# A change to a kernel

A Trainium2 kernel in raw Bass. Each change is traced through the code before it is run; then its result is given, and at the end why.

## The inputs

From the reference program:

~~~python
D_MODEL = 2048
BATCH = 1
SEQ = 256
DEPTH = 2
N_MIXERS = 2
N_HEADS = 16
HEAD_DIM = D_MODEL // N_HEADS
D_FF = 4 * D_MODEL
CONV_WIDTH = 3
Q_BLOCK = 128
N_ATTN_LAYERS = (DEPTH + 1) // 2
N_CONV_LAYERS = DEPTH // 2
N_MOD = 6
DEEPNORM_ALPHA = (2.0 * DEPTH) ** 0.25
DEEPNORM_BETA = (8.0 * DEPTH) ** -0.25
LN_EPS = 1e-5
MOD_INIT_SCALE = 0.1
kernel_name = "hybrid_stickbreak_shortconv_deepnorm_adaln"
_drawn_inputs = setup_inputs
def setup_inputs(seed: int = 0) -> dict:
    key = jax.random.key(seed)
    ks = jax.random.split(key, 20)
    d, f = D_MODEL, D_FF
    nrm = jax.random.normal
    x = nrm(ks[0], (BATCH, SEQ, d), jnp.float32)
    c = nrm(ks[1], (BATCH, d), jnp.float32)
    mod_w = nrm(ks[2], (DEPTH, d, N_MOD * d), jnp.float32) * (d ** -0.5) * MOD_INIT_SCALE
    mod_b = nrm(ks[3], (DEPTH, N_MOD * d), jnp.float32) * 0.01
    ln_g = 1.0 + 0.02 * nrm(ks[4], (DEPTH, 2, d), jnp.float32)
    ln_b = 0.02 * nrm(ks[5], (DEPTH, 2, d), jnp.float32)
    v_col_scale = jnp.concatenate([jnp.ones((2 * d,), jnp.float32),
                                   jnp.full((d,), DEEPNORM_BETA, jnp.float32)])
    attn_w_qkv = nrm(ks[6], (N_ATTN_LAYERS, d, 3 * d), jnp.float32) * (d ** -0.5) * v_col_scale
    attn_w_o = nrm(ks[7], (N_ATTN_LAYERS, d, d), jnp.float32) * (d ** -0.5) * DEEPNORM_BETA
    conv_w_in = nrm(ks[8], (N_CONV_LAYERS, d, 3 * d), jnp.float32) * (d ** -0.5)
    conv_w = nrm(ks[9], (N_CONV_LAYERS, CONV_WIDTH, d), jnp.float32) * (CONV_WIDTH ** -0.5)
    conv_b = nrm(ks[10], (N_CONV_LAYERS, d), jnp.float32) * 0.01
    conv_w_out = nrm(ks[11], (N_CONV_LAYERS, d, d), jnp.float32) * (d ** -0.5) * DEEPNORM_BETA
    mlp_w1 = nrm(ks[12], (DEPTH, d, f), jnp.float32) * (d ** -0.5) * DEEPNORM_BETA
    mlp_b1 = nrm(ks[13], (DEPTH, f), jnp.float32) * 0.01
    mlp_w2 = nrm(ks[14], (DEPTH, f, d), jnp.float32) * (f ** -0.5) * DEEPNORM_BETA
    mlp_b2 = nrm(ks[15], (DEPTH, d), jnp.float32) * 0.01
    return {"x": x, "c": c, "mod_w": mod_w, "mod_b": mod_b, "ln_g": ln_g, "ln_b": ln_b,
            "attn_w_qkv": attn_w_qkv, "attn_w_o": attn_w_o,
            "conv_w_in": conv_w_in, "conv_w": conv_w, "conv_b": conv_b, "conv_w_out": conv_w_out,
            "mlp_w1": mlp_w1, "mlp_b1": mlp_b1, "mlp_w2": mlp_w2, "mlp_b2": mlp_b2}
def setup_inputs(seed=0):
    import zlib
    import numpy as np
    out = dict(_drawn_inputs(seed))
    spreads = {}
    factors = {'mod_b': 5.646, 'conv_b': 8.0, 'mlp_b1': 8.0, 'mlp_b2': 5.372}
    for name, (base, spread) in spreads.items():
        noise = np.random.default_rng([zlib.crc32(name.encode()), seed]).standard_normal(out[name].shape)
        drawn = base * np.exp(spread * noise) if base else spread * noise
        out[name] = __import__('jax').numpy.asarray(drawn.astype(out[name].dtype))
    for name, factor in factors.items():
        out[name] = (out[name] * factor).astype(out[name].dtype)
    return out
~~~

## The kernel

This version passes the check below. Parts that the changes do not touch are left out, as marked.

~~~python
from contextlib import ExitStack
import numpy as np
import concourse.bass as bass
from concourse import mybir
F32 = mybir.dt.float32
F32R = mybir.dt.float32r
ALU = mybir.AluOpType
ACT = mybir.ActivationFunctionType
P = 128
CREDIT_RAW = 8
CREDIT_SPLIT = 4
CREDIT_BANKS = 2
# ... lines 13 to 15 left out
def build_trunk(nc, x, c, mod_w, mod_b, ln_g, ln_b, attn_w_qkv, attn_w_o,
                conv_w_in, conv_w, conv_b, conv_w_out, mlp_w1, mlp_b1, mlp_w2, mlp_b2, out):
    _, T, D = x.shape
    DEPTH = mod_w.shape[0]
    FF = mlp_w1.shape[2]
    KT = D // P
    TT = T // P
    HEADS = KT
    GC = 512
    GT = GC // P
    NCH = 8
# ... lines 27 to 29 left out
    SLOTS = 4
# ... lines 31 to 36 left out
    assert DEPTH == 2 and T == 2 * P and KT == 16 and conv_w.shape[1] == 3
    W_O = 3 * NG
    W_MLP = [W_O + NG, 0]
# ... lines 40 to 43 left out
    W_TAIL = [W_O, W_CIN - NG, W_COUT, W_END - NG]
# ... lines 45 to 53 left out
    LEADING = 6
    VISITS = ([(0, g, (0,)) for g in range(LEADING)] + [(0, g, (1,)) for g in range(LEADING)]
              + [(0, g, (0, 1)) for g in range(LEADING, QKV)]
# ... lines 57 to 59 left out
    N_VISITS = len(VISITS)
    QC = QKV * PART_CH
    BANK0 = N_VISITS - W_O
    def goes_on(v):
        return LEADING <= v < 2 * LEADING or QKV + LEADING <= v < N_VISITS
    MODT = UNITS * KT
    RING = 5
    WIDE = 2 * GC
# ... lines 68 to 87 left out
    def gates_split(b):
        return sum(is_gate(i) for i in range(b + 1))
    def reduced(b):
        return sum(not is_gate(i) for i in range(2, b + 1))
    def mods_written(b):
        return 2 * STARTS + sum(not is_gate(i) for i in range(STARTS, b + 1))
    def chained(i):
        if i < START_TILES:
            return i // PAIRS * PART_OPS + 2 * (i % PAIRS + 1)
        return 2 * PART_OPS + i - START_TILES + 1
    def tile_loaded(i):
        return 16 * sum(2 if s < START_TILES else 1 for s in range(i % RING, i + 1, RING))
    def block_chained(b):
        return PART_OPS * (b + 1) if b < 2 else chained(KT * b - 1)
    AHEAD = 4
    N_O, N_HEADS, N_MLP0 = W_O * NCH, W_O * NCH + SLOTS, W_MLP[0] * NCH
    FIRST_STEP = LEADING
    TILES_FIRST = START_TILES
# ... lines 106 to 111 stand in the diff
    TWO_TILES = (10, 13, 16, 18, 30, 36, 42, 48, 54, 60, 66, 71, 76, 81, 86, 90)
    NO_TILES = (19, 20, 21, 22, 23)
    def start_tile(n):
        return PAIRS + (n - 1) * PAIRS // (LEADING - 1)
    def tiles_early(n):
        if n < N_O:
            return 0 if n <= FIRST_STEP or n in NO_TILES else 2 if n in TWO_TILES else 1
        return int(n < N_HEADS + 20)
    TURN_BEHIND = {5: (0,), 6: (1,), 7: (2, 3)}
    H_HIGH_ORDER = [(0, 0), (0, 1), (0, 2), (1, 0), (1, 1), (0, 3), (1, 2), (1, 3)]
    H_LOW_ORDER = [(0, 0), (0, 1), (1, 0), (0, 2), (1, 1), (0, 3), (1, 2), (1, 3)]
    def h_highs(n, t, q):
        return n * TT * NG + H_HIGH_ORDER.index((t, q)) + 1
    def h_lows(n, t, q):
        return n * TT * NG + H_LOW_ORDER.index((t, q)) + 1
    TILES_OF = [tiles_early(n) for n in range(N_MLP0)]
    done = TILES_FIRST + N_HEAD_TILES + sum(TILES_OF)
    for n0, n1, unit in ((N_MLP0 + 8, W_TAIL[1] * NCH + 20, UNITS + SHIFT_F),
                         (W_CIN * NCH + 8, W_COUT * NCH + 20, UNITS + SCALE_F),
                         (W_MLP[1] * NCH + 12, W_MLP[1] * NCH + 160, UNITS + GATE_F)):
        first, last, free = done, block_of(unit) * KT, 0
        TILES_OF += [0] * (n0 - len(TILES_OF))
        while done < last:
            n, now = len(TILES_OF), 0
            wanted = first + (n - n0 + 1) * (last - first) / (n1 - n0)
            while n >= free and done + now < min(wanted, last) and now < 2:
                now += 1
                if (done + now) % KT == 0:
                    b = (done + now) // KT
# ... lines 141 to 143 left out
            done += now
# ... lines 145 to 156 left out
    ctx = ExitStack()
    with ctx:
        def sb(name, shape, dt=F32):
            return ctx.enter_context(nc.sbuf_tensor(name, shape, dt))
        def sem(name):
            return ctx.enter_context(nc.semaphore(name))
        with ExitStack() as early:
            q_t = early.enter_context(nc.sbuf_tensor("q_t", [P, KT, T], F32))
            k_t = early.enter_context(nc.sbuf_tensor("k_t", [P, KT, T], F32))
            v_tok = early.enter_context(nc.sbuf_tensor("v_tok", [P, TT, D], F32))
            early.enter_context(nc.sbuf_tensor("under_res", [P, TT, D], F32))
        with ExitStack() as early:
            early.enter_context(nc.sbuf_tensor("under_hid", [P, 2, KT, T], F32R))
            spare_high = early.enter_context(nc.sbuf_tensor("spare_high", [P, SPARES, CK, GC], F32R))
            spare_low = early.enter_context(nc.sbuf_tensor("spare_low", [P, SPARES, CK, GC], F32R))
        hid_high = sb("hid_high", [P, KT, T], F32R)
        hid_low = sb("hid_low", [P, KT, T], F32R)
        y = sb("y", [P, KT, T])
        res = sb("res", [P, TT, D])
        h_high = sb("h_high", [P, KT, T], F32R)
        h_low = sb("h_low", [P, KT, T], F32R)
        raw = sb("raw", [P, NCH, CK, GC])
        w_high = sb("w_high", [P, SLOTS, CK, GC], F32R)
        w_low = sb("w_low", [P, SLOTS, CK, GC], F32R)
        mod_raw = sb("mod_raw", [P, RING, WIDE])
# ... lines 182 to 187 stand in the diff
        soft = [sig_rows[:, i * ZC:(i + 1) * ZC] for i in range(2)]
        sp = [sig_rows[:, (2 + i) * ZC:(3 + i) * ZC] for i in range(3)]
        gate_high = sb("gate_high", [P, WIDE], F32R)
        with ExitStack() as before_heads:
            gate_low = before_heads.enter_context(nc.sbuf_tensor("gate_low", [P, WIDE], F32R))
        probs = sb("probs", [P, 3, ZC])
        vrow = sig_rows[:, 0:5 * P].rearrange("p (b n) -> p b n", b=5)
        vec = sb("vec", [P, V_ALL])
        mod = sb("mod", [P, DEPTH * MODT])
        cond = sb("cond", [P, 2, KT])
        coef = sb("coef", [P, LNS - 1, 3, KT])
        coef0 = sb("coef0", [P, KT])
# ... lines 200 to 206 stand in the diff
        roots = sb("roots", [P, TT, 3])
# ... lines 208 to 214 stand in the diff
        def turned_sums(b):
            return bank[4], bank[1 if b == HEADS_BLOCK else 7]
        c_ps = bank[5][:, 0:KT]
        def start_ps(v):
            return bank[2 * (v % 2)], bank[2 * (v % 2) + 1]
        def x_in_ps(k):
            return bank[5 + k % GT // 2][:, T * (k % 2):T * (k % 2 + 1)]
        def h0_pieces(b):
            if b == 0:
                return [(slice(k, k + 1), stage[:, 0, k:k + 1]) for k in range(GT // 2)]
            return [(start_tiles(b), stage[:, 0, GT // 2:GT] if b == 1 else stage[:, (b - 1) % 2])]
# ... lines 226 to 231 stand in the diff
        x_in = sem("x_in")
        gate_in = sem("gate_in")
        rows_in = sem("rows_in")
        y_in = sem("y_in")
        consts = sem("consts")
        raw_in = [sem(f"raw_in{j}") for j in range(NCH)]
        mod_in = [sem(f"mod_in{r}") for r in range(RING)]
        raw_used = sem("raw_used")
        high_done = sem("high_done")
        chunk_mult = sem("chunk_mult")
        banks_free = sem("banks_free")
        parts_out = sem("parts_out")
        post_done = sem("post_done")
        rows_done = sem("rows_done")
        half_mult = sem("half_mult")
        rows_turned = sem("rows_turned")
        pads = sem("pads")
        hidden_high = sem("hidden_high")
        squared = sem("squared")
        mod_chain = sem("mod_chain")
        gate_upper = sem("gate_upper")
        gate_split = sem("gate_split")
        mod_sums = sem("mod_sums")
        mod_reduced = sem("mod_reduced")
        mod_done = sem("mod_done")
        gate_done = sem("gate_done")
        turned = sem("turned")
        turned_out = sem("turned_out")
        cond_act = sem("cond_act")
        cond_dve = sem("cond_dve")
        coefs = sem("coefs")
        h_act = sem("h_act")
# ... lines 264 to 271 stand in the diff
        ln_tmp = sem("ln_tmp")
        ln_res = sem("ln_res")
        ln_stat = sem("ln_stat")
        ln_chain = sem("ln_chain")
        root_act = sem("root_act")
        xn_done = sem("xn_done")
        xn_turned = sem("xn_turned")
        x_free = sem("x_free")
        h_high_done = sem("h_high_done")
        h_done = sem("h_done")
        res_done = sem("res_done")
        pre_tmp = sem("pre_tmp")
        out_mean = sem("out_mean")
        out_done = sem("out_done")
        out_dma = sem("out_dma")
        qkv_rows = attn_w_qkv[0].rearrange("(k p) n -> p k n", p=P)
        wo_rows = attn_w_o[0].rearrange("(k p) n -> p k n", p=P)
# ... lines 289 to 295 left out
        g_row, b_row = flat(q_t[:, KT // 2:KT, :]), flat(k_t[:, KT // 2:KT, :])
# ... lines 297 to 336 left out
        block = ctx.enter_context(nc.Block())
        @block.sync
        def _(sp_):
            mod_units = mod_rows[0].rearrange("p k (u n) -> p k u n", n=D)
            def weights(w):
                if w < W_MLP[0]:
                    return wo_rows, 0, (w - W_O) * GC
# ... lines 344 to 353 left out
            def load_chunk(n):
                if n < N_O:
# ... lines 356 to 365 left out
            def load_tiles(i0, i1):
                for i in range(i0, i1):
# ... lines 368 to 376 left out
                    elif b < QUARTERS:
# ... lines 378 to 388 left out
            for n in range(1, LEADING):
                load_tiles(start_tile(n), start_tile(n + 1))
                load_chunk(n)
            load_tiles(start_tile(LEADING), START_TILES)
# ... lines 393 to 396 left out
                m = n - 1 if n < QC - 1 else n - AHEAD
                if FIRST_STEP <= m and (n < QC - 1 or n >= QC - 2 + AHEAD):
                    load_tiles(TILE_AT[m], TILE_AT[m] + TILES_OF[m])
            heads0 = TILE_AT[N_HEADS] - N_HEAD_TILES
            for i in range(AHEAD):
                load_chunk(N_HEADS + AHEAD + i)
                load_tiles(heads0 + i * N_HEAD_TILES // AHEAD, heads0 + (i + 1) * N_HEAD_TILES // AHEAD)
            load_tiles(TILE_AT[N_HEADS], TILE_AT[N_HEADS + AHEAD])
            for n in range(N_HEADS + 2 * AHEAD, N_CHUNKS):
                load_chunk(n)
                load_tiles(TILE_AT[n - AHEAD], TILE_AT[n - AHEAD + 1])
            o_rows = out[0].rearrange("(t p) d -> p t d", p=P)
            for t in range(TT):
                for q in range(NG):
                    sp_.wait_ge(out_done, NG * t + q + 1)
                    sp_.dma_start(o_rows[:, t, cols(q)], res[:, t, cols(q)]).then_inc(out_dma, 16)
            sp_.wait_ge(out_dma, 16 * NG * TT)
# ... lines 414 to 438 stand in the diff
                ins.then_inc(coefs, 1)
                pool.wait_ge(coefs, n_coef[0])
            def coefficients(n):
                half = n % 2
                g = vec[:, V_LNG + n * KT:V_LNG + (n + 1) * KT]
                b = vec[:, V_LNB + n * KT:V_LNB + (n + 1) * KT]
                k = coef[:, n]
                nl = (n + 1) // 2
                sh = nl * MODT + (SHIFT_M if half else SHIFT_F) * KT
                sc = sh + KT
                step(pool.tensor_scalar(k[:, SC1], mod[:, sc:sc + KT], 1.0, 1.0, ALU.add, ALU.mult))
                step(pool.tensor_tensor(k[:, A_], k[:, SC1], g, ALU.mult))
                step(pool.tensor_tensor(k[:, B_], k[:, SC1], b, ALU.mult))
                step(pool.tensor_tensor(k[:, B_], k[:, B_], mod[:, sh:sh + KT], ALU.add))
            need = [SCALE_F, UNITS + SCALE_M, UNITS + SCALE_F]
            for n in range(LNS - 1):
                pool.wait_ge(mod_done, mods_written(block_of(need[n])))
# ... lines 456 to 461 left out
        def _(act):
# ... lines 463 to 477 left out
            act.nop().then_inc(banks_free, CREDIT_BANKS)
            act.wait_ge(c_turned, 1)
            act.activation(cond[:, 0, :], c_ps, ACT.Exp, scale=-1.0).then_inc(cond_act, 1)
            act.wait_ge(turned, 5)
            act.activation(vec[:, 0:V_CW], bank[7][:, 0:V_CW], ACT.Copy).then_inc(turned_out, 1)
            act.activation(vec[:, V_CW:V_ALL], bank[6][:, 0:V_ALL - V_CW], ACT.Copy).then_inc(turned_out, 1)
# ... lines 484 to 493 left out
            def load_later(n, g):
                if g == 1:
                    load_gate(n + 1)
                elif n % 2 == 0 and g > 1:
# ... lines 498 to 500 left out
                    b = GATE_AT[n]
                    act.wait_ge(mod_chain, block_chained(b))
                    if gates_split(b) > 1:
                        act.wait_ge(mod_sums, previous_gate(b) + 1)
                    act.activation(gate_high[:, :], mod_acc[:, b % 2, :], ACT.Copy).then_inc(gate_upper, 1)
                act.wait_ge(raw_in[n % NCH], n // NCH * 16 + 16)
                act.wait_ge(chunk_mult, free_after(n) + 1 + CREDIT_SPLIT)
                act.activation(chunk_slots(n)[0], raw[:, n % NCH], ACT.Copy).then_inc(high_done, 1)
            def highs(w, late=None, first=SLOTS):
                for j in range(first, NCH):
                    high(w * NCH + j)
                    if late and j == SLOTS:
                        late()
                for j in range(SLOTS):
                    high((w + 1) * NCH + j)
                act.wait_ge(chunk_mult, w * NCH + (CREDIT_SPLIT + NCH))
            def soft_log(s):
                e = soft[s % 2]
# ... lines 519 to 525 stand in the diff
                act.activation(e, e, ACT.Ln, bias=1.0).then_inc(att_l, 1)
            def visit_banks(v):
                r, g, _ = VISITS[v]
                if g >= QK:
                    rows = v_tok[:, :, cols(g - QK)]
                    return [(start_ps(v)[t][:, :], rows[:, t, :]) for t in range(TT)]
                rows = flat((q_t, k_t)[g // NG][:, g % NG * GT:(g % NG + 1) * GT, :])
                return [(start_ps(v)[b][:, :], rows[:, b * 2 * T:(b + 1) * 2 * T]) for b in range(2)]
            def take_out(v):
                act.wait_ge(chunk_mult, LAST_CHUNK[v] + 1 + CREDIT_SPLIT)
                r, g, _ = VISITS[v]
                for src, dst in visit_banks(v):
                    ins = act.activation(dst, src, ACT.Copy,
                                         scale=ZSCALE if r == QUARTERS - 1 and g < NG else 1.0)
                ins.then_inc(parts_out if goes_on(v + 2) else banks_free, 1)
            def put_back(v):
                act.wait_ge(parts_out, sum(goes_on(u) for u in range(2, v + 1)))
                for dst, src in visit_banks(v):
                    ins = act.activation(dst, src, ACT.Copy)
                ins.then_inc(banks_free, 1)
            def make_h0(b):
                act.wait_ge(cond_dve, b + 4)
                act.wait_ge(turned, 5 + max(b, 1))
                for ks, rows in h0_pieces(b):
                    for t in range(ks.start, ks.stop):
                        act.activation(rows[:, t - ks.start, :], x_in_ps(t), ACT.Identity,
                                       scale=coef0[:, t:t + 1], bias=mod[:, t:t + 1]).then_inc(h_act, 1)
                    act.wait_ge(h_act, ks.stop)
                    act.activation(h_high[:, ks, :], rows, ACT.Copy).then_inc(h0_high, 1)
            visit_at = {n + SLOTS: v for v, n in LAST_CHUNK.items()}
# ... lines 556 to 566 stand in the diff
                    if goes_on(v + 2):
                        put_back(v + 2)
                if n == LEADING + 2:
                    make_h0(1)
                high(n)
                if n % QC == QC - 1 and n // QC + 1 < QUARTERS:
                    make_h0(n // QC + 2)
                if n == QC:
                    load_gate(0)
            def empty(par, dst):
                act.activation(dst(0), bank[2 * par][:, :], ACT.Copy)
                act.activation(dst(1), bank[2 * par + 1][:, :], ACT.Copy).then_inc(banks_free, 1)
            def copy_rows(par, dst):
                act.activation(dst[:, 0, :], bank[2 * par][:, :], ACT.Copy)
                act.activation(dst[:, 1, :], bank[2 * par + 1][:, :], ACT.Copy).then_inc(rows_done, 1)
# ... lines 582 to 595 stand in the diff
                output_high(o)
            def make_h(n, t, q):
                i = (n * TT + t) * NG + q
                act.wait_ge(xn_turned, i + 1)
                if t:
                    act.wait_ge(h_done, h_lows(n, 0, q))
                elif n:
                    act.wait_ge(h_done, h_lows(n - 1, 1, q))
                for m in range(GT):
                    k = q * GT + m
                    ins = act.activation(turned_h(q)[:, m, :], x_ps[i % NG][:, m * P:(m + 1) * P], ACT.Identity,
                                         scale=coef[:, n, A_, k:k + 1], bias=coef[:, n, B_, k:k + 1])
                ins.then_inc(x_free, 1)
            def make_h_high(n, t, q):
                act.wait_ge(x_free, (n * TT + t) * NG + q + 1)
                act.activation(h_high[:, q * GT:(q + 1) * GT, toks(t)], turned_h(q), ACT.Copy).then_inc(h_high_done, 1)
            def make_both(n, t, q):
                make_h(n, t, q)
                make_h_high(n, t, q)
            def root(n, t):
# ... lines 616 to 620 left out
                act.activation(r, r, ACT.Exp, scale=-0.5).then_inc(root_act, 1)
# ... lines 622 to 659 left out
            def turned_hidden(layer, f, g):
# ... lines 661 to 664 left out
                for m in range(GT):
                    at = f * KT + g * GT + b1 + m
                    ins = act.activation(feat[:, m, :], bank[2 * (g % 2) + m // 2][:, T * (m % 2):T * (m % 2 + 1)],
                                         ACT.Relu, bias=vec[:, at:at + 1])
                ins.then_inc(banks_free, 1)
                act.wait_ge(banks_free, w + BANK0 + CREDIT_BANKS + 1)
# ... lines 671 to 704 left out
        def _(dve):
# ... lines 706 to 714 left out
            def add_tiles(i0, i1):
                for i in range(i0, i1):
# ... lines 717 to 719 left out
                    if b == 0:
                        part, pair = divmod(i, PAIRS)
                        sums = [mod_acc[:, part, 0:GC], mod_acc[:, part, GC:WIDE]]
                        for a in range(2):
                            k = 2 * pair + a
                            if pair == 0:
                                dve.tensor_scalar(sums[a], rows[:, a * GC:(a + 1) * GC], cond[:, 1, k:k + 1], None,
                                                  ALU.mult).then_inc(mod_chain, 1)
                            else:
                                dve.wait_ge(mod_chain, chained(i - 1) - 1 + a)
                                dve.scalar_tensor_tensor(out=sums[a], in0=rows[:, a * GC:(a + 1) * GC],
                                                         scalar=cond[:, 1, k:k + 1], in1=sums[a],
                                                         op0=ALU.mult, op1=ALU.add).then_inc(mod_chain, 1)
                        if pair == PAIRS - 1:
                            dve.wait_ge(mod_chain, chained(i))
                            dve.tensor_tensor(sums[0], sums[0], sums[1], ALU.add).then_inc(mod_chain, 1)
# ... lines 736 to 743 left out
            def write_block(b):
                dve.wait_ge(mod_sums, b + 1)
                if not is_gate(b) and b > 1:
                    for i, ps in enumerate(turned_sums(b)):
                        dve.tensor_reduce(sums[:, i * GT:(i + 1) * GT], ps[:, :].rearrange("p (m n) -> p m n", m=GT),
                                          mybir.AxisListType.X, ALU.add).then_inc(mod_reduced, 1)
                    dve.wait_ge(mod_reduced, 2 * reduced(b))
                if b < STARTS:
# ... lines 752 to 754 left out
                    for part, unit in ((0, SHIFT_M), (1, SCALE_M)):
                        t = unit * KT + ks.start
                        dve.tensor_tensor(mod[:, t:t + n], (sums if b > 1 else mod_ps)[:, n * part:n * (part + 1)],
# ... lines 758 to 770 left out
                dve.tensor_tensor(mod[:, t:t + WT], sums[:, 0:WT], vec[:, V_MODB + t:V_MODB + t + WT],
# ... lines 772 to 782 left out
            def step(n):
                low(n)
                if n in GATE_AT:
                    b = GATE_AT[n]
                    dve.wait_ge(gate_upper, gates_split(b))
                    dve.tensor_tensor(gate_low[:, :], mod_acc[:, b % 2, :], gate_high[:, :].bitcast(F32), ALU.subtract
                                      ).then_inc(gate_split, 1)
                if n in WRITE_AFTER:
                    write_block(WRITE_AFTER[n])
                add_tiles(TILE_AT[n], TILE_AT[n] + TILES_OF[n])
                if n % QC == QC - 1 and n // QC + 1 < QUARTERS:
                    low_h0(n // QC + 2)
            def steps(w, between=None, late=None, late_at=SLOTS, each=None, first=SLOTS):
                for j in range(first, SLOTS + NCH):
                    if between and j == NCH:
                        between()
                    step(w * NCH + j)
                    if late and j == late_at:
                        late()
                    if each:
                        each(j - SLOTS)
            add_tiles(0, PAIRS)
            write_block(0)
            low(0)
            low_h0(0)
            for n in range(1, LEADING):
                add_tiles(start_tile(n), start_tile(n + 1))
                low(n)
            add_tiles(start_tile(LEADING), START_TILES)
            step(LEADING)
# ... lines 813 to 832 stand in the diff
                    softplus(s)
                if s == HEADS_WRITE:
                    write_block(HEADS_BLOCK)
                add_tiles(head_tile, head_tile + HEAD_TILES.get(s, 0))
                head_tile += HEAD_TILES.get(s, 0)
                o = s - 4
                if o < 0:
                    continue
                dve.wait_ge(att_hi, o + 1)
                dve.tensor_tensor(h_low[:, o, :], o_ps[o % 2], h_high[:, o, :].bitcast(F32),
                                  ALU.subtract).then_inc(att_lo, 1)
            def take(n, g, t):
                w = W_TAIL[n] + g
                if g == NG - 1 and t == 0:
                    dve.wait_ge(half_mult, n + 1)
                else:
                    dve.wait_ge(chunk_mult, w * NCH + CREDIT_SPLIT + NCH)
                dve.wait_ge(gate_done, 2 * HALVES * (n + 1))
                ins = dve.scalar_tensor_tensor(out=scaled[:, t, :], in0=gate_row[:, cols(g)], scalar=1.0,
                                               in1=bank[2 * (g % 2) + t][:, :], op0=ALU.add, op1=ALU.mult)
# ... lines 853 to 855 left out
                else:
                    ins.then_inc(banks_free, 1)
                    dve.wait_ge(banks_free, BANK0 + CREDIT_BANKS + w + 1)
# ... lines 859 to 908 left out
            def tail(n, before=None):
# ... lines 910 to 913 left out
                for j in range(SLOTS, NCH):
                    step(last + j)
# ... lines 916 to 922 left out
                step(after)
# ... lines 924 to 926 left out
                step(after + 1)
                step(after + 2)
# ... lines 929 to 935 left out
                step(after + 3)
# ... lines 937 to 939 left out
                step(after + 4)
                low_h(n, 0, 3)
                low_h(n, 1, 2)
                step(after + 5)
                step(after + 6)
                low_h(n, 1, 3)
                step(after + 7)
# ... lines 947 to 971 left out
            def down_group(layer, f, g):
# ... lines 973 to 976 left out
                for t in range(TT):
                    yt = y_tok[:, t, cols(g)]
                    ins = dve.tensor_tensor(yt, yt, bank[2 * (g % 2) + t][:, :], ALU.add)
                ins.then_inc(banks_free, 1)
# ... lines 981 to 989 left out
            def turned_conv(i):
# ... lines 991 to 993 left out
                dve.wait_ge(banks_free, w + BANK0 + CREDIT_BANKS + 1)
# ... lines 995 to 1007 left out
                dve.tensor_tensor(gated[:, :, 2:T + 2], feat, y[:, g * GT:(g + 1) * GT, :], ALU.mult
                                  ).then_inc(conv_step, 1)
                steps_ = 1 + 2 * GT
                for tap in (2, 1, 0):
                    for m in range(GT):
# ... lines 1013 to 1015 left out
                        src = gated[:, m, tap:tap + T]
# ... lines 1017 to 1047 left out
        def _(pe):
            pe.nop().then_inc(chunk_mult, CREDIT_SPLIT)
            pe.wait_ge(consts, 5)
# ... lines 1051 to 1055 left out
            for b, n in enumerate(rows):
                dst = bank[7 if b < 3 else 6]
                pe.transpose(dst[:, at[b]:at[b] + n], vrow[0:n, b, :], ident[0:n, 0:n]).then_inc(turned, 1)
# ... lines 1059 to 1070 left out
            def feature_row(dsts, k, wh, wl, first, last):
                for m in range(GT):
                    c = slice(m * P, (m + 1) * P)
                    dst = dsts[m // 2][:, T * (m % 2):T * (m % 2 + 1)]
                    pe.matmul(dst, wh[:, c], h_high[:, k, :], start=first and m % 2 == 0, stop=False,
                              skip_group_check=True)
                    pe.matmul(dst, wh[:, c], h_low[:, k, :], start=False, stop=False, skip_group_check=True)
                    ins = pe.matmul(dst, wl[:, c], h_high[:, k, :], start=False, stop=last,
                                    skip_group_check=True)
                return ins
            def token_row(par, t, k, wh, wl, high, low, first, last):
                dst, c = bank[2 * par + t][:, :], slice(t * P, (t + 1) * P)
                pe.matmul(dst, high[:, k, c], wh, start=first, stop=False, skip_group_check=True)
                pe.matmul(dst, high[:, k, c], wl, start=False, stop=False, skip_group_check=True)
                return pe.matmul(dst, low[:, k, c], wh, start=False, stop=last, skip_group_check=True)
            def turn(u, par, rows):
                pe.wait_ge(rows_done, u + 1)
                for m in range(GT):
                    for t in range(TT):
                        at = T * (m % 2) + P * t
                        ins = pe.transpose(bank[2 * par + m // 2][:, at:at + P], rows[:, t, m * P:(m + 1) * P],
                                           ident[:])
                ins.then_inc(rows_turned, 1)
            def sum_mod(b):
                acc = mod_acc[:, b % 2, :]
                if is_gate(b):
                    pe.wait_ge(gate_split, gates_split(b))
                else:
                    pe.wait_ge(mod_chain, block_chained(b))
                if is_gate(b):
                    for i in range(2):
                        pe.matmul(gate_ps[i][:, :], ones[:], gate_high[:, cols(i)], start=True, stop=False)
                        ins = pe.matmul(gate_ps[i][:, :], ones[:], gate_low[:, cols(i)], start=False, stop=True)
                elif b > 1:
                    for t in range(WT):
                        dst = turned_sums(b)[t // GT][:, t % GT * P:(t % GT + 1) * P]
                        ins = pe.transpose(dst, acc[:, t * P:(t + 1) * P], ident[:])
                else:
                    for t in range(WT // 2):
                        ins = pe.matmul(mod_ps[:, t:t + 1], acc[:, t * P:(t + 1) * P], ones[:, 0:1].bitcast(F32),
                                        start=True, stop=True)
                ins.then_inc(mod_sums, 1)
# ... lines 1113 to 1131 stand in the diff
                if jj == jjs[0]:
                    pe.wait_ge(banks_free, v + 1)
                pe.wait_ge(raw_used, CREDIT_RAW + n + 1)
                wh, wl = w_high[:, n % SLOTS], w_low[:, n % SLOTS]
                for kk in range(CK):
                    k = CK * jj + kk
                    pe.wait_ge(h0_done, k + 1 if r == 0 and jj == 0 else H0_PIECES[r + 1])
                    begins, ends = r == 0 and k == 0, k == GT - 1
                    if g < QK:
                        ins = feature_row(start_ps(v), r * GT + k, wh[:, kk, :], wl[:, kk, :], begins, ends)
                    else:
                        for t in range(TT):
                            ins = token_row(v % 2, t, r * GT + k, wh[:, kk, :], wl[:, kk, :], h_high, h_low,
                                            begins, ends)
                ins.then_inc(chunk_mult, 1)
                if n == LEADING - 2:
                    sum_mod(1)
# ... lines 1149 to 1158 stand in the diff
                for kk in range(CK):
                    for t in tiles:
                        k = CK * j + kk
                        ins = token_row(par, t, k, wh[:, kk, :], wl[:, kk, :], high, low, k == 0, k == KT - 1)
                return ins
            def group(w, par, high, low, ready=None, hook=None, hook_at=TURN_AFTER):
                pe.wait_ge(banks_free, w + BANK0 + 1)
                for j in range(NCH):
                    if ready:
                        ready(j)
                    chunk(w, par, j, range(TT), high, low).then_inc(chunk_mult, 1)
                    if hook and j == hook_at:
                        hook()
                    sum_after(w * NCH + j)
            def last_group(n, par, high, low, ready=None):
                w = W_TAIL[n] + NG - 1
                pe.wait_ge(banks_free, w + BANK0 + 1)
                alone = 0 if w == END else NCH - HELD
# ... lines 1177 to 1194 left out
                    if i >= NG:
                        pe.wait_ge(x_free, i - NG + 1)
                    for m in range(GT):
                        at = (q * GT + m) * P
                        ins = pe.transpose(x_ps[i % NG][:, m * P:(m + 1) * P], res[:, t, at:at + P], ident[:])
                    ins.then_inc(xn_turned, 1)
            def first_group(n):
                w = W_TAIL[n] + NG
                pe.wait_ge(banks_free, w + BANK0 + 1)
                for t in range(TT):
                    for j in range(SLOTS):
                        pe.wait_ge(h_done, h_lows(n, t, j * CK // GT))
                        ins = chunk(w, 0, j, (t,), h_high, h_low)
                        if t:
                            ins.then_inc(chunk_mult, 1)
                        elif j == SLOTS - 2:
                            turn_xn(n, 1, range(NG))
                for j in range(SLOTS, NCH):
# ... lines 1213 to 1244 stand in the diff
            def o_ready(j):
                pe.wait_ge(att_lo, CK * (j + 1))
            def o_ready_first(j):
                if j in (1, 2):
                    heads(STEPS - 3 + j)
                o_ready(j)
            def tail(n, high, low, ready, first_ready, before=None):
                w0 = W_TAIL[n]
                for g in range(NG - 1):
                    group(w0 + g, g % 2, high, low, ready if g else first_ready, None if g else before)
                last_group(n, (NG - 1) % 2, high, low, ready)
                if n < LNS - 1:
                    first_group(n)
            def mlp(layer):
                w0, s0, u0 = W_MLP[layer], S_MLP[layer], U_MLP[layer]
                for f in range(FC):
                    wf, sf, uf = w0 + f * (2 * NG), s0 + f * NG, u0 + f * NG
                    for g in range(NG):
# ... lines 1263 to 1297 left out
~~~

## The check

Each version is built for the chip and then run in the instruction-level simulator with its race detector on. The run must end, and the outputs must be finite and agree with the reference within bounds. A version can fail by a data race, a semaphore race, a deadlock, NaN or inf, wrong values, a read of memory that it has not written, or a refusal by the build. The simulator fills memory that was never written with NaN and refuses most reads of bytes that still belong to an earlier tile.

## Change 1, to the kernel above

~~~diff
--- before.py
+++ after.py
@@ -106,6 +106,9 @@
     X_LOAD, X_TURN = 9, 14
     HEAD_TILES = {s: 1 for s in range(3, 16)} | {16: 2, 17: 2, 18: 2, 19: 1}
     N_HEAD_TILES = sum(HEAD_TILES.values())
+    SCORES_AT = {N_O - 10: 0, N_O - 7: 1, N_O - 2: 2}
+    SOFT_AT = {N_O - 5: 0, N_O - 1: 1, N_O + SLOTS - 1: 2}
+    SOFTPLUS_AT = {N_O - 3: 0, N_O: 1, N_O + SLOTS - 1: 2}
     HEADS_BLOCK, HEADS_SUM, HEADS_WRITE = 8, 12, 14
     SUMS_AFTER = {18: 2, 38: 3, 52: 4, 69: 5, 82: 6, 92: 7, N_HEADS + 3: 9, N_HEADS + 20: 10}
     WRITE_AFTER = {20: 2, 42: 3, 56: 4, 73: 5, 86: 6, 96: 7, N_HEADS + 7: 9, N_HEADS + 26: 10}
@@ -182,6 +185,8 @@
         mod_acc = sb("mod_acc", [P, 2, WIDE])
         gate_row = sb("gate_row", [P, D])
         stage = sb("stage", [P, 2, GT, T])
+        with ExitStack() as before_tails:
+            masked = before_tails.enter_context(nc.sbuf_tensor("masked", [P, P], F32R))
         gated = sb("gated", [P, GT, T + 2])
         ZC = T + P
         sig_rows = stage[:, :, :, :].rearrange("p a g t -> p (a g t)")
@@ -200,7 +205,7 @@
         ident = sb("ident", [P, P])
         ones = sb("ones", [P, P], F32R)
         neg_ones = sb("neg_ones", [P, P])
-        neg_tri = sb("neg_tri", [P, P])
+        neg_tri = sb("neg_tri", [P, P], F32R)
         stats = sb("stats", [P, TT, NG, 6])
         sums = sb("sums", [P, WT])
         moments = sb("moments", [P, TT, 2])
@@ -208,7 +213,7 @@
         SC1, A_, B_ = range(3)
         bank = [ctx.enter_context(nc.psum_tensor(f"bank{i}", [P, 512], F32)) for i in range(8)]
         mod_ps = bank[4]
-        z_ps = [bank[5], bank[0], bank[6], bank[7]]
+        z_ps = [bank[(5, 6, 7, 0)[s % 4]] for s in range(HEADS - 1)] + [bank[4]]
         o_ps = [bank[2][:, 0:T], bank[3][:, 0:T]]
         x_ps = [bank[5], bank[6], bank[7], bank[4]]
         gate_ps = [bank[4], bank[7]]
@@ -226,6 +231,7 @@
         H0_PIECES = [sum(len(h0_pieces(i)) for i in range(b + 1)) for b in range(STARTS)]
         LEAD = 3
         STEPS = HEADS + 3
+        MASK = 2.0 ** 100
         c_in = sem("c_in")
         c_turned = sem("c_turned")
         small_in = sem("small_in")
@@ -264,8 +270,8 @@
         h0_high = sem("h0_high")
         h0_done = sem("h0_done")
         att_z, att_act, att_l = sem("att_z"), sem("att_act"), sem("att_l")
-        att_sp, att_spm, att_cum = sem("att_sp"), sem("att_spm"), sem("att_cum")
-        att_a, att_am, att_o = sem("att_a"), sem("att_am"), sem("att_o")
+        att_sp, att_cum = sem("att_sp"), sem("att_cum")
+        att_a, att_o = sem("att_a"), sem("att_o")
         att_hi, att_lo = sem("att_hi"), sem("att_lo")
         conv_step = sem("conv_step")
         conv_c = sem("conv_c")
@@ -414,25 +420,18 @@
         @block.gpsimd
         def _(pool):
             pool.memset(ident[:], 0.0).then_inc(consts, 1)
-            pool.memset(neg_tri[:], -1.0).then_inc(consts, 1)
+            pool.memset(neg_tri[:].bitcast(F32), -1.0).then_inc(consts, 1)
             pool.memset(neg_ones[:], -1.0).then_inc(consts, 1)
             pool.memset(ones[:].bitcast(F32), 1.0).then_inc(consts, 1)
             pool.wait_ge(consts, 4)
             pool.affine_select(out=ident[:], in_=ident[:], compare_op=ALU.not_equal, fill=1.0, base=0,
                                pattern=[[-1, P]], channel_multiplier=1).then_inc(consts, 1)
-            pool.affine_select(out=neg_tri[:], in_=neg_tri[:], compare_op=ALU.is_ge, fill=0.0, base=0,
+            pool.affine_select(out=neg_tri[:], in_=neg_tri[:].bitcast(F32), compare_op=ALU.is_ge, fill=0.0, base=0,
                                pattern=[[-1, P]], channel_multiplier=1).then_inc(consts, 1)
-            def causal(t, done):
-                v = t.rearrange("p (b q) -> p b q", b=3)[:, 0:3:2, :]
-                pool.affine_select(out=v, in_=v, compare_op=ALU.is_gt, fill=0.0, base=0,
-                                   pattern=[[0, 2], [1, P]], channel_multiplier=-1).then_inc(done, 1)
-            for s in range(HEADS + 2):
-                if s < HEADS:
-                    pool.wait_ge(att_sp, s + 1)
-                    causal(sp[s % 3], att_spm)
-                if s >= 2:
-                    pool.wait_ge(att_a, s - 1)
-                    causal(probs[:, (s - 2) % 3, :], att_am)
+            pool.memset(masked[:].bitcast(F32), 0.0).then_inc(consts, 1)
+            pool.wait_ge(consts, 7)
+            pool.affine_select(out=masked[:], in_=masked[:].bitcast(F32), compare_op=ALU.not_equal, fill=MASK, base=0,
+                               pattern=[[-1, P]], channel_multiplier=1).then_inc(consts, 1)
             n_coef = [0]
             def step(ins):
                 n_coef[0] += 1
@@ -519,7 +518,7 @@
                 act.wait_ge(att_z, s + 1)
                 if s >= 2:
                     act.wait_ge(att_sp, s - 1)
-                act.activation(e, z_ps[s % 4][:, 0:ZC], ACT.Abs).then_inc(att_act, 1)
+                act.activation(e, z_ps[s][:, 0:ZC], ACT.Abs).then_inc(att_act, 1)
                 act.wait_ge(att_act, 2 * s + 1)
                 act.activation(e, e, ACT.Exp, scale=-1.0).then_inc(att_act, 1)
                 act.wait_ge(att_act, 2 * s + 2)
@@ -556,11 +555,8 @@
             high(0)
             make_h0(0)
             for n in range(1, N_O + SLOTS):
-                if n == N_O:
-                    soft_log(0)
-                elif n == N_O + SLOTS - 1:
-                    for s in range(1, LEAD):
-                        soft_log(s)
+                if n in SOFT_AT:
+                    soft_log(SOFT_AT[n])
                 if n in visit_at:
                     v = visit_at[n]
                     take_out(v)
@@ -582,14 +578,16 @@
             def output_high(o):
                 act.wait_ge(att_o, o + 1)
                 act.activation(h_high[:, o, :], o_ps[o % 2], ACT.Copy).then_inc(att_hi, 1)
-            for s in range(2, HEADS + 2):
-                if LEAD <= s < HEADS:
-                    soft_log(s)
-                a = s - 2
+            def attend(a):
                 act.wait_ge(att_cum, a + 1)
                 if a >= 3:
                     act.wait_ge(att_o, a - 2)
-                act.activation(probs[:, a % 3, :], z_ps[a % 4][:, 0:ZC], ACT.Exp).then_inc(att_a, 1)
+                act.activation(probs[:, a % 3, :], z_ps[a][:, 0:ZC], ACT.Exp).then_inc(att_a, 1)
+            attend(0)
+            for s in range(LEAD, HEADS + 2):
+                if s < HEADS:
+                    soft_log(s)
+                attend(s - 2)
                 if s >= 4:
                     output_high(s - 4)
             for o in range(HEADS - 2, HEADS):
@@ -813,20 +811,16 @@
             write_block(1)
             step(LEADING + 1)
             low_h0(1)
-            for n in range(LEADING + 2, N_O + 1):
-                step(n)
             def softplus(s):
                 dve.wait_ge(att_l, s + 1)
                 if s >= 3:
                     dve.wait_ge(att_cum, s - 2)
-                dve.scalar_tensor_tensor(out=sp[s % 3], in0=z_ps[s % 4][:, 0:ZC], scalar=0.0,
+                dve.scalar_tensor_tensor(out=sp[s % 3], in0=z_ps[s][:, 0:ZC], scalar=0.0,
                                          in1=soft[s % 2], op0=ALU.max, op1=ALU.add).then_inc(att_sp, 1)
-            softplus(0)
-            for n in range(N_O + 1, N_O + SLOTS - 1):
+            for n in range(LEADING + 2, N_O + SLOTS):
                 step(n)
-            for s in range(1, LEAD):
-                softplus(s)
-            step(N_O + SLOTS - 1)
+                if n in SOFTPLUS_AT:
+                    softplus(SOFTPLUS_AT[n])
             head_tile = TILE_AT[N_HEADS] - N_HEAD_TILES
             for s in range(LEAD, STEPS + 1):
                 if s < HEADS:
@@ -1113,19 +1107,38 @@
             def sum_after(n):
                 if n in SUMS_AFTER:
                     sum_mod(SUMS_AFTER[n])
-            pe.wait_ge(consts, 6)
+            pe.wait_ge(consts, 8)
             def scores(s):
-                z = z_ps[s % 4]
-                if s >= 4:
+                z = z_ps[s]
+                if s == HEADS - 1:
+                    pe.wait_ge(mod_reduced, 2 * reduced(HEADS_BLOCK))
+                elif s >= 4:
                     pe.wait_ge(att_a, s - 3)
                 pe.matmul(z[:, 0:T], k_t[:, s, 0:P], q_t[:, s, :], start=True, stop=False,
                           skip_group_check=True)
-                pe.matmul(z[:, T:ZC], k_t[:, s, P:T], q_t[:, s, P:T], start=False, stop=True,
+                pe.matmul(z[:, T:ZC], k_t[:, s, P:T], q_t[:, s, P:T], start=False, stop=False,
+                          skip_group_check=True)
+                pe.matmul(z[:, 0:ZC].rearrange("p (b q) -> p b q", b=3)[:, 0:3:2, :], masked[:],
+                          neg_tri[:].unsqueeze(1).broadcast_to([P, 2, P]), start=False, stop=True,
                           skip_group_check=True).then_inc(att_z, 1)
-            def lead_scores():
-                pe.wait_ge(banks_free, BANK0 + CREDIT_BANKS + W_O - 1)
-                for s in range(1, LEAD):
-                    scores(s)
+            def sums(a):
+                z, m = z_ps[a], sp[a % 3]
+                pe.wait_ge(att_sp, a + 1)
+                pe.matmul(z[:, 0:T], neg_tri[:].bitcast(F32), m[:, 0:T], start=False, stop=False, skip_group_check=True)
+                pe.matmul(z[:, P:T], neg_ones[:], m[:, T:ZC], start=False, stop=False, skip_group_check=True)
+                pe.matmul(z[:, T:ZC], neg_tri[:].bitcast(F32), m[:, T:ZC], start=False, stop=True,
+                          skip_group_check=True).then_inc(att_cum, 1)
+            def output(o):
+                dst = o_ps[o % 2]
+                if o == 0:
+                    pe.wait_ge(banks_free, BANK0 + CREDIT_BANKS + W_O)
+                pe.wait_ge(att_a, o + 1)
+                if o >= 2:
+                    pe.wait_ge(att_lo, o - 1)
+                pe.matmul(dst, v_tok[:, 0, o * P:(o + 1) * P], probs[:, o % 3, 0:T],
+                          start=True, stop=False, skip_group_check=True)
+                pe.matmul(dst[:, P:T], v_tok[:, 1, o * P:(o + 1) * P], probs[:, o % 3, T:ZC],
+                          start=False, stop=True, skip_group_check=True).then_inc(att_o, 1)
             sum_mod(0)
             for n, (v, jj) in enumerate(CHUNKS):
                 r, g, jjs = VISITS[v]
@@ -1149,10 +1162,12 @@
                 sum_after(n)
                 if n % QC == X_TURN and n // QC + 1 < QUARTERS:
                     turn_x(n // QC + 1)
-                if n == N_O - 5:
-                    scores(0)
-                elif n == N_O - 2:
-                    lead_scores()
+                if n in SCORES_AT:
+                    if SCORES_AT[n] == LEAD - 1:
+                        pe.wait_ge(mod_reduced, 2 * reduced(HEADS_BLOCK - 1))
+                    scores(SCORES_AT[n])
+            sums(0)
+            pe.wait_ge(banks_free, BANK0 + CREDIT_BANKS + W_O - 1)
             def chunk(w, par, j, tiles, high, low):
                 pe.wait_ge(raw_used, w * NCH + CREDIT_RAW + j + 1)
                 wh, wl = chunk_slots(w * NCH + j)
@@ -1213,32 +1228,13 @@
                     pe.wait_ge(h_done, h_lows(n, 1, j * CK // GT))
                     chunk(w, 0, j, range(TT), h_high, h_low).then_inc(chunk_mult, 1)
                     sum_after(w * NCH + j)
-            def sums(a):
-                z, m = z_ps[a % 4], sp[a % 3]
-                pe.wait_ge(att_spm, a + 1)
-                pe.matmul(z[:, 0:T], neg_tri[:], m[:, 0:T], start=False, stop=False, skip_group_check=True)
-                pe.matmul(z[:, P:T], neg_ones[:], m[:, T:ZC], start=False, stop=False, skip_group_check=True)
-                pe.matmul(z[:, T:ZC], neg_tri[:], m[:, T:ZC], start=False, stop=True,
-                          skip_group_check=True).then_inc(att_cum, 1)
-            def output(o):
-                dst = o_ps[o % 2]
-                if o == 0:
-                    pe.wait_ge(banks_free, BANK0 + CREDIT_BANKS + W_O)
-                pe.wait_ge(att_am, o + 1)
-                if o >= 2:
-                    pe.wait_ge(att_lo, o - 1)
-                pe.matmul(dst, v_tok[:, 0, o * P:(o + 1) * P], probs[:, o % 3, 0:T],
-                          start=True, stop=False, skip_group_check=True)
-                pe.matmul(dst[:, P:T], v_tok[:, 1, o * P:(o + 1) * P], probs[:, o % 3, T:ZC],
-                          start=False, stop=True, skip_group_check=True).then_inc(att_o, 1)
             def heads(s):
-                if LEAD <= s < HEADS:
+                if s < HEADS:
                     scores(s)
-                if 2 <= s < HEADS + 2:
+                if s < HEADS + 2:
                     sums(s - 2)
-                if s >= 3:
-                    output(s - 3)
-            for s in range(2, STEPS - 2):
+                output(s - 3)
+            for s in range(LEAD, STEPS - 2):
                 heads(s)
                 if s == HEADS_SUM:
                     sum_mod(HEADS_BLOCK)
~~~

### Trace

1. Hunks in order.
   - Tables: `SCORES_AT`, `SOFT_AT`, `SOFTPLUS_AT` place heads 0 to 2 inside the QKV chunk loop.
   - SBUF: `masked` [P,P] F32R is allocated and released just before `gated`; `neg_tri` becomes F32R.
   - PSUM: `z_ps` has 16 entries, cycling through banks 5,6,7,0, with head 15 in bank 4.
   - `MASK` = 2**100 is added. `att_spm` and `att_am` go.
   - Pool: the `causal` loop goes; a memset and select of `masked` come.
   - ACT: `soft_log` uses `z_ps[s]`; the loop becomes `attend`.
   - DVE: `softplus` moves into the step loop.
   - PE: `scores` gains a masking matmul and a `mod_reduced` wait; `sums` and `output` move, and the `heads` loop now starts at `LEAD`.

2. Constants. NG = 4, NCH = 8 and CK = 2, so N_O = 12*8 = 96. Each quarter has 24 chunks. There are 6+6+6+36 = 54 visits, BANK0 = 54-12 = 42. Scores come after chunks 86, 89, 94; `soft_log` before ACT n = 91, 95, 99; `softplus` after DVE n = 93, 96, 99.

3. Pool `consts`: four memsets, two selects, then the `masked` memset make 7. `pool.wait_ge(consts, 7)` separates that memset from its select, which makes 8. PE's first `wait_ge(consts, 5)` still needs the ident select, the fifth instruction on one queue, and `pe.wait_ge(consts, 8)` precedes the first use of `masked` and `neg_tri`. This closes.

4. Mask arithmetic. `neg_tri[p,j]` is -1 where p-j >= 0, else 0. `masked` is 2**100 on the diagonal. The product gives -2**100 where key >= query. The removed `causal` kept query-key > 0, so the masked set is the same. The view `[:, 0:3:2, :]` picks columns 0:128 and 256:384, the two diagonal blocks. The powers of two are exact.

5. Does 2**100 give inf or NaN? Abs gives 2**100; Exp at scale -1 gives 0; Ln with bias 1 gives 0; `softplus` gives max(-2**100,0)+0 = 0. The suffix sums are then the same as with `sp` masked. The last Exp of about -2**100 gives 0. All finite.

6. Matmul legality and bits. Both operands of the new matmul are F32R; the select writes every element as F32R. Output is [P,2,P], 256 columns in one bank; the repeated moving operand is only a read. The first matmul has `start=True`, which by the Trainium skill's PSUM page clears the whole bank's bits in the written quadrants; the second overwrites columns 256:384, the third accumulates. `sums` bitcasts `neg_tri` to F32 beside F32 `sp`. This closes.

7. Are q and k of head 0 final at chunk 86? Its k group is g = 4, r = 3: visit 46, chunks 80 and 81. Chunk 86 opens visit 49 and waits `banks_free` >= 50: credit 2 plus visits 0 to 47. Visit 46 has been taken out. Heads 1 to 3 lie in the same groups. Later heads follow the wait 42+2+11 = 55, that is visits 0 to 52. Closed.

8. Bank 5 and 6 at chunks 86 and 89: `x_in_ps` uses them last for the turn at chunk 62, read by `make_h0(4)` at ACT n = 71; chunk 72 onward waits `h0_done`. Free. Stage, which holds `soft` and `sp`: its last h0 read is `low_h0(4)`, and `h0_done` also precedes chunk 86, hence `soft_log(0)`, which waits `att_z`. Free.

9. Bank 7, scores(2) at chunk 94: `sum_mod(7)` wrote banks 4 and 7 after chunk 92. `pe.wait_ge(mod_reduced, 2 * reduced(HEADS_BLOCK - 1))` covers the DVE reduces if block 7 is not a gate. The body of `is_gate` is left out; blocks 5 and 6 as gates fit the tables. The wait guards the read under that layout.

10. Can that wait deadlock? DVE writes block 7 in step(96), after low(96), which needs high(96). Slot reuse asks for chunk 92, already done. DVE n = 93 runs softplus(0), fed by soft_log(0) at ACT n = 91 from chunk 86. ACT n = 95 runs soft_log(1), fed from chunk 89. ACT n = 95 take_out(51) needs chunk 91. None needs chunk 95. ACT n = 97 take_out(52) needs chunk 93. ACT n = 99 soft_log(2) needs scores(2), then take_out(53) needs chunk 95, which PE runs directly after. DVE softplus(2) follows step(99). No cycle.

11. After the loop: sums(0) needs `att_sp` 1, set at DVE 93. heads(3): scores(3) in bank 0 after visit 52 (banks 0,1) is out; sums(1) needs softplus(1), after step(96); output(0) needs `banks_free` 56 and attend(0), which needs sums(0). ACT s = 3: soft_log(3), attend(1). Consistent.

12. Middle trip, s = 9: scores(9) is in bank 6, used by head 5, and waits `att_a` >= 6, so attend(5) is complete. sums(7) waits `att_sp` 8; output(6) waits attend(6), run in ACT s = 8 after sums(6) of heads(8), and `att_lo` 5, from DVE s = 8. `sp` reuse waits `att_cum` s-2, `soft` reuse waits `att_sp` s-1, `probs` reuse waits `att_o` a-2. All hold with Pool absent, because PE now reads directly what DVE and ACT signal.

13. Head 15, bank 4: `sum_mod(8)` follows heads(12), into banks 4 and 1. scores(15) waits reduced(8), from DVE s = 14 after softplus(14), which needs scores(14) in heads(14), and sums(11). No cycle. The next user of bank 4 is `sum_mod(9)` after chunk 103, behind heads(18), whose output(15) waits `att_a` 16. Bank 7 (head 14) is covered likewise.

14. Bank 0 at the first W_O chunk: last held by head 11; output(11) in heads(14) waited `att_a` 12. Bank 1's block 8 reduction was awaited in scores(15). heads runs 3 to 16, then 17 and 18 inside chunks 1 and 2: sums(15) and output(14), then output(15). All 16 heads are covered.

15. Does anything write `gated`'s first 128 floats before scores(15)? Pool's shown setup does not. DVE's conv write of `gated` is far later. The pad memset and the definition of `scaled` are left out; a tail write on DVE waits `chunk_mult` for a W_O group, after scores(15). Pool's coefficients may begin earlier now, but still wait `mod_done` for block 10, written at chunk 126. No printed early writer.

16. `probs` lies over released `gate_low`. attend(0) waits `att_cum`, after PE's `sum_mod(6)` at chunk 82. Closed.

17. Weighing: no fault stands. The riskiest access is scores(2) into bank 7 at chunk 94, closed by its `mod_reduced` wait; the unseen pad memset is the remaining doubt. The version is expected to pass.

Verdict before the run: it passes the check (chance of passing: 85 in 100).

### Result

The version passed the check. It also gave the right result on a Trainium2 chip.

## Why change 1 passed

A near version failed with a data race:

~~~text
RaceCondition: Single-core race (core 0)
READ(ident) without proper synchronization with prior op WRITE(ident) which is Pool instruction #11, but this READ is only synchronized with Pool instructions through #9.
Prior Instruction I-2394 :  PL TensorScalarAffineSelect out=[dt.float32@ident_set:[[128, 128], [1, 128]]] in=[R[Pool_val_1065353216_2395], dt.float32@ident_set:[[128, 128], [1, 128]]] base=0 pattern=[[-1, 128]] channel_multiplier=1 compare_op=AluOpType.not_equal fill_value=nan  update:S[consts]++1
[cut]
~~~

From that version to this one (the hunks that bear on the fault; 7 others are left out):

~~~diff
--- before.py
+++ after.py
@@ -421,15 +421,16 @@
         def _(pool):
             pool.memset(ident[:], 0.0).then_inc(consts, 1)
-            pool.memset(neg_tri[:], -1.0).then_inc(consts, 1)
+            pool.memset(neg_tri[:].bitcast(F32), -1.0).then_inc(consts, 1)
             pool.memset(neg_ones[:], -1.0).then_inc(consts, 1)
             pool.memset(ones[:].bitcast(F32), 1.0).then_inc(consts, 1)
-            pool.memset(masked[:].bitcast(F32), 0.0).then_inc(consts, 1)
-            pool.wait_ge(consts, 5)
+            pool.wait_ge(consts, 4)
             pool.affine_select(out=ident[:], in_=ident[:], compare_op=ALU.not_equal, fill=1.0, base=0,
                                pattern=[[-1, P]], channel_multiplier=1).then_inc(consts, 1)
-            pool.affine_select(out=neg_tri[:], in_=neg_tri[:], compare_op=ALU.is_ge, fill=0.0, base=0,
+            pool.affine_select(out=neg_tri[:], in_=neg_tri[:].bitcast(F32), compare_op=ALU.is_ge, fill=0.0, base=0,
                                pattern=[[-1, P]], channel_multiplier=1).then_inc(consts, 1)
-            pool.affine_select(out=masked[:].bitcast(F32), in_=masked[:].bitcast(F32), compare_op=ALU.not_equal,
-                               fill=MASK, base=0, pattern=[[-1, P]], channel_multiplier=1).then_inc(consts, 1)
+            pool.memset(masked[:].bitcast(F32), 0.0).then_inc(consts, 1)
+            pool.wait_ge(consts, 7)
+            pool.affine_select(out=masked[:], in_=masked[:].bitcast(F32), compare_op=ALU.not_equal, fill=MASK, base=0,
+                               pattern=[[-1, P]], channel_multiplier=1).then_inc(consts, 1)
             n_coef = [0]
             def step(ins):
~~~

The place most open to breakage was the `consts` count. PE's unchanged `pe.wait_ge(consts, 5)` is the first gate before transposes that read `ident`. Its threshold works only if the `ident` select is among the first five increments.

The near version put the `masked` memset among the first memsets and used `pool.wait_ge(consts, 5)`. Five memsets alone then met PE's 5, and the `ident` select was only the sixth increment. The message says this: the `ident` write is Pool instruction #11, while the read is synchronized only through #9, likely the fifth memset. The reader is likely a PE transpose that reads `ident` behind that wait.

This version keeps four memsets and `pool.wait_ge(consts, 4)`, so the `ident` select is increment 5, as in the kernel before the change. The `masked` memset comes after both selects, as increment 7. `pool.wait_ge(consts, 7)` orders it before its own select, increment 8, and PE waits for 8 before `scores`.

The deciding rule is in the code and the message: a wait on a count covers only the increments that can make up that count. The near version on a chip: not run.

The trace in hindsight. The forecast was right. Step 3 decided it: it recounted four memsets, two selects, the `masked` memset as 7 and its select as 8, and saw that PE's wait for 5 still needs the `ident` select. That is the near version's exact fault.



Step 9 rested on the left-out body of `is_gate`, step 7 on left-out visit lines, and step 15 on the left-out pad memset and definition of `scaled`. The pass settles these doubts for the simulator, and the correct chip result shows no harm there. Step 17 ranked `scores(2)` in bank 7 as riskiest; the near run instead failed at the access closed in step 3.

To carry over. When a setup instruction that increments a shared semaphore is added, recount which instruction supplies each waited value, above all for unchanged waits on other engines. Add new increments after those an existing threshold must cover, or raise that threshold.
